# Layer-norm variance, LRU gate and weight-split scheduling in the conformer/LRU mixing stage

A Trainium2 kernel in raw Bass, reviewed for correctness before it was run.

## The reference

~~~python
import jax, jax.numpy as jnp
from jax import lax
import numpy as np
D_MODEL = 1024
BATCH = 1
SEQ = 512
DEPTH = 1
DEC_BATCH = 8
DEC_SEQ = 4
PAST_LEN = 4096
PAGE_SIZE = 128
D_RNN = D_MODEL
N_LRU_BLOCKS = 16
LRU_BLOCK = D_RNN // N_LRU_BLOCKS
LRU_CONV_W = 4
LRU_C = 8.0
D_CONV = D_MODEL
CONF_CONV_W = 31
N_EXPERTS = 16
N_GROUPS = 4
EXPERTS_PER_GROUP = N_EXPERTS // N_GROUPS
TOP_K = 2
D_EXPERT = D_MODEL // 2
N_IN = 2 * D_RNN + 2 * D_CONV + 2 * D_MODEL
SPLITS = [D_RNN, 2 * D_RNN, 2 * D_RNN + D_CONV, 2 * D_RNN + 2 * D_CONV, 2 * D_RNN + 2 * D_CONV + D_MODEL]
RMS_EPS = 1e-6
LN_EPS = 1e-5
kernel_name = 'hawk_conformer_moe_adaln_step'
def rmsnorm(x, g):
    xf = x.astype(jnp.float32)
    y = xf * lax.rsqrt(jnp.mean(xf * xf, axis=-1, keepdims=True) + RMS_EPS)
    return (y * g.astype(jnp.float32)).astype(x.dtype)
def layernorm(x, g, b):
    xf = x.astype(jnp.float32)
    mu = jnp.mean(xf, axis=-1, keepdims=True)
    xc = xf - mu
    var = jnp.mean(xc * xc, axis=-1, keepdims=True)
    y = xc * lax.rsqrt(var + LN_EPS) * g.astype(jnp.float32) + b.astype(jnp.float32)
    return y.astype(x.dtype)
def causal_dwconv(u, buf, w, b):
    width = w.shape[0]
    full = jnp.concatenate([buf.astype(u.dtype), u], axis=1)
    y = lax.conv_general_dilated(full, w[:, None, :].astype(u.dtype), window_strides=(1,),
                                 padding='VALID', dimension_numbers=('NWC', 'WIO', 'NWC'),
                                 feature_group_count=u.shape[-1])
    return y + b.astype(u.dtype), full[:, -(width - 1):]
def rg_lru(x, h0, start, wa, ba, wx, bx, lam):
    bsz, t_len, ch = x.shape
    f32 = jnp.float32
    xf = x.astype(f32)
    xb = xf.reshape(bsz, t_len, N_LRU_BLOCKS, LRU_BLOCK)
    r = jax.nn.sigmoid(jnp.einsum('bthi,hij->bthj', xb, wa.astype(f32)).reshape(bsz, t_len, ch) + ba.astype(f32))
    i = jax.nn.sigmoid(jnp.einsum('bthi,hij->bthj', xb, wx.astype(f32)).reshape(bsz, t_len, ch) + bx.astype(f32))
    log_a = -LRU_C * r * jax.nn.softplus(-lam.astype(f32))
    a = jnp.exp(log_a)
    mult = jnp.sqrt(-jnp.expm1(2.0 * log_a))
    reset = ((start + jnp.arange(t_len)) == 0)[None, :, None]
    a = jnp.where(reset, 0.0, a)
    mult = jnp.where(reset, 1.0, mult)
    bterm = mult * i * xf
    bterm = bterm.at[:, 0].add(a[:, 0] * h0.astype(f32))
    def comb(left, right):
        a1, b1 = left
        a2, b2 = right
        return a1 * a2, a2 * b1 + b2
    _, h = lax.associative_scan(comb, (a, bterm), axis=1)
    return h.astype(x.dtype), h[:, -1]
def moe(h, w_router, b_router, w_gate, w_up, w_down):
    bsz, t_len, d = h.shape
    hf = h.reshape(bsz * t_len, d)
    logits = hf.astype(jnp.float32) @ w_router.astype(jnp.float32) + b_router.astype(jnp.float32)
    probs = jax.nn.softmax(logits, axis=-1)
    grp_top, _ = lax.top_k(probs.reshape(-1, N_GROUPS, EXPERTS_PER_GROUP), TOP_K)
    grp = jnp.argmax(grp_top.sum(-1), axis=-1)
    in_grp = (jnp.arange(N_EXPERTS) // EXPERTS_PER_GROUP)[None, :] == grp[:, None]
    vals, idx = lax.top_k(jnp.where(in_grp, probs, -1.0), TOP_K)
    wts = vals / jnp.sum(vals, axis=-1, keepdims=True)
    combine = jnp.sum(jax.nn.one_hot(idx, N_EXPERTS, dtype=jnp.float32) * wts[..., None], axis=1)
    out = jnp.zeros(hf.shape, jnp.float32)
    for e in range(N_EXPERTS):
        ye = (jax.nn.silu(hf @ w_gate[e]) * (hf @ w_up[e])) @ w_down[e]
        out = out + combine[:, e:e + 1] * ye.astype(jnp.float32)
    return out.astype(h.dtype).reshape(bsz, t_len, d)
def layer(x, c, start, h0, lru_buf, conf_buf, w_ada, b_ada, g_mix, g_ffn, w_in, b_in,
          lru_conv_w, lru_conv_b, lru_wa, lru_ba, lru_wx, lru_bx, lru_lambda, w_lru_o,
          conf_conv_w, conf_conv_b, conf_ln_g, conf_ln_b, w_conf_o, w_out,
          w_router, b_router, w_gate, w_up, w_down):
    mod = jax.nn.silu(c) @ w_ada + b_ada
    sh1, sc1, gt1, sh2, sc2, gt2 = jnp.split(mod[:, None, :], 6, axis=-1)
    hm = rmsnorm(x, g_mix) * (1.0 + sc1) + sh1
    proj = hm @ w_in + b_in
    u_lru, gate_lru, conf_a, conf_b, bg_lru, bg_conf = jnp.split(proj, SPLITS, axis=-1)
    xc, new_lru_buf = causal_dwconv(u_lru, lru_buf, lru_conv_w, lru_conv_b)
    hseq, h_last = rg_lru(xc, h0, start, lru_wa, lru_ba, lru_wx, lru_bx, lru_lambda)
    out_a = (hseq * jax.nn.gelu(gate_lru)) @ w_lru_o
    glu = conf_a * jax.nn.sigmoid(conf_b)
    dc, new_conf_buf = causal_dwconv(glu, conf_buf, conf_conv_w, conf_conv_b)
    out_b = jax.nn.silu(layernorm(dc, conf_ln_g, conf_ln_b)) @ w_conf_o
    merged = jax.nn.sigmoid(bg_lru) * out_a + jax.nn.sigmoid(bg_conf) * out_b
    x = x + gt1 * (merged @ w_out)
    hf = rmsnorm(x, g_ffn) * (1.0 + sc2) + sh2
    x = x + gt2 * moe(hf, w_router, b_router, w_gate, w_up, w_down)
    return x, h_last, new_lru_buf, new_conf_buf
def setup_inputs(seed: int = 0) -> dict:
    key = jax.random.key(seed)
    ks = jax.random.split(key, 40)
    f32 = jnp.float32
    nrm = lambda k, s, sc: jax.random.normal(k, s, f32) * sc
    a0 = jax.random.uniform(ks[20], (DEPTH, D_RNN), f32, 0.9, 0.999)
    s = a0 ** (1.0 / LRU_C)
    lam = jnp.log(s) - jnp.log1p(-s)
    return {
        'x_prompt': nrm(ks[0], (BATCH, SEQ, D_MODEL), 1.0),
        'x_sample': nrm(ks[1], (DEC_BATCH, DEC_SEQ, D_MODEL), 1.0),
        'state_lru_h': nrm(ks[2], (DEPTH, DEC_BATCH, D_RNN), 0.5),
        'state_lru_conv': nrm(ks[3], (DEPTH, DEC_BATCH, LRU_CONV_W - 1, D_RNN), 1.0),
        'state_conf_conv': nrm(ks[4], (DEPTH, DEC_BATCH, CONF_CONV_W - 1, D_CONV), 1.0),
        'c_prompt': nrm(ks[5], (BATCH, D_MODEL), 1.0),
        'c_sample': nrm(ks[6], (DEC_BATCH, D_MODEL), 1.0),
        'w_ada': nrm(ks[7], (DEPTH, D_MODEL, 6 * D_MODEL), 0.5 * D_MODEL ** -0.5),
        'b_ada': nrm(ks[8], (DEPTH, 6 * D_MODEL), 0.02),
        'g_mix': 1.0 + nrm(ks[9], (DEPTH, D_MODEL), 0.05),
        'g_ffn': 1.0 + nrm(ks[10], (DEPTH, D_MODEL), 0.05),
        'w_in': nrm(ks[11], (DEPTH, D_MODEL, N_IN), D_MODEL ** -0.5),
        'b_in': nrm(ks[12], (DEPTH, N_IN), 0.02),
        'lru_conv_w': nrm(ks[13], (DEPTH, LRU_CONV_W, D_RNN), LRU_CONV_W ** -0.5),
        'lru_conv_b': nrm(ks[14], (DEPTH, D_RNN), 0.02),
        'lru_wa': nrm(ks[15], (DEPTH, N_LRU_BLOCKS, LRU_BLOCK, LRU_BLOCK), LRU_BLOCK ** -0.5),
        'lru_ba': nrm(ks[16], (DEPTH, D_RNN), 0.02),
        'lru_wx': nrm(ks[17], (DEPTH, N_LRU_BLOCKS, LRU_BLOCK, LRU_BLOCK), LRU_BLOCK ** -0.5),
        'lru_bx': nrm(ks[18], (DEPTH, D_RNN), 0.02),
        'lru_lambda': lam,
        'w_lru_o': nrm(ks[19], (DEPTH, D_RNN, D_MODEL), D_RNN ** -0.5),
        'conf_conv_w': nrm(ks[21], (DEPTH, CONF_CONV_W, D_CONV), CONF_CONV_W ** -0.5),
        'conf_conv_b': nrm(ks[22], (DEPTH, D_CONV), 0.02),
        'conf_ln_g': 1.0 + nrm(ks[23], (DEPTH, D_CONV), 0.05),
        'conf_ln_b': nrm(ks[24], (DEPTH, D_CONV), 0.02),
        'w_conf_o': nrm(ks[25], (DEPTH, D_CONV, D_MODEL), D_CONV ** -0.5),
        'w_out': nrm(ks[26], (DEPTH, D_MODEL, D_MODEL), D_MODEL ** -0.5),
        'w_router': nrm(ks[27], (D_MODEL, N_EXPERTS), D_MODEL ** -0.5),
        'b_router': nrm(ks[28], (N_EXPERTS,), 0.01),
        'w_gate': nrm(ks[29], (DEPTH, N_EXPERTS, D_MODEL, D_EXPERT), D_MODEL ** -0.5),
        'w_up': nrm(ks[30], (DEPTH, N_EXPERTS, D_MODEL, D_EXPERT), D_MODEL ** -0.5),
        'w_down': nrm(ks[31], (DEPTH, N_EXPERTS, D_EXPERT, D_MODEL), D_EXPERT ** -0.5),
        'g_final': 1.0 + nrm(ks[32], (D_MODEL,), 0.05),
    }
def reference(x_prompt, x_sample, state_lru_h, state_lru_conv, state_conf_conv, c_prompt, c_sample,
              w_ada, b_ada, g_mix, g_ffn, w_in, b_in, lru_conv_w, lru_conv_b, lru_wa, lru_ba,
              lru_wx, lru_bx, lru_lambda, w_lru_o, conf_conv_w, conf_conv_b, conf_ln_g, conf_ln_b,
              w_conf_o, w_out, w_router, b_router, w_gate, w_up, w_down, g_final):
    xp, xs = x_prompt, x_sample
    hp_list, lcp_list, ccp_list = [], [], []
    hs_list, lcs_list, ccs_list = [], [], []
    for l in range(DEPTH):
        lw = (w_ada[l], b_ada[l], g_mix[l], g_ffn[l], w_in[l], b_in[l], lru_conv_w[l], lru_conv_b[l],
              lru_wa[l], lru_ba[l], lru_wx[l], lru_bx[l], lru_lambda[l], w_lru_o[l],
              conf_conv_w[l], conf_conv_b[l], conf_ln_g[l], conf_ln_b[l], w_conf_o[l], w_out[l],
              w_router, b_router, w_gate[l], w_up[l], w_down[l])
        h0p = jnp.zeros((BATCH, D_RNN), jnp.float32)
        lbp = jnp.zeros((BATCH, LRU_CONV_W - 1, D_RNN), xp.dtype)
        cbp = jnp.zeros((BATCH, CONF_CONV_W - 1, D_CONV), xp.dtype)
        xp, hp, lcp, ccp = layer(xp, c_prompt, 0, h0p, lbp, cbp, *lw)
        xs, hs, lcs, ccs = layer(xs, c_sample, PAST_LEN, state_lru_h[l], state_lru_conv[l],
                                 state_conf_conv[l], *lw)
        hp_list.append(hp); lcp_list.append(lcp); ccp_list.append(ccp)
        hs_list.append(hs); lcs_list.append(lcs); ccs_list.append(ccs)
    y_prompt = rmsnorm(xp, g_final)
    y_sample = rmsnorm(xs, g_final)
    return (y_prompt, y_sample,
            jnp.stack(hp_list), jnp.stack(lcp_list), jnp.stack(ccp_list),
            jnp.stack(hs_list), jnp.stack(lcs_list), jnp.stack(ccs_list))
_drawn_inputs = setup_inputs
def setup_inputs(seed=0):
    import zlib
    import numpy as np
    out = dict(_drawn_inputs(seed))
    spreads = {}
    factors = {'lru_ba': 8.0, 'lru_bx': 6.71, 'conf_conv_b': 6.421, 'conf_ln_b': 8.0}
    for name, (base, spread) in spreads.items():
        noise = np.random.default_rng([zlib.crc32(name.encode()), seed]).standard_normal(out[name].shape)
        drawn = base * np.exp(spread * noise) if base else spread * noise
        out[name] = __import__('jax').numpy.asarray(drawn.astype(out[name].dtype))
    for name, factor in factors.items():
        out[name] = (out[name] * factor).astype(out[name].dtype)
    return out
~~~

## The kernel before

This version passed the check below.

Parts that the change does not touch are left out, as marked.

~~~python
from contextlib import ExitStack
import concourse.bass as bass
from concourse import mybir
F32 = mybir.dt.float32
F32R = mybir.dt.float32r
BF16 = mybir.dt.bfloat16
I32 = mybir.dt.int32
ALU = mybir.AluOpType
ACT = mybir.ActivationFunctionType
AX = mybir.AxisListType.X
P = 128
D = 1024
KC = D // P
TP = 512
NS, TS = 8, 4
TSAMP = NS * TS
T = TP + TSAMP
HALF = T // 2
NSEQ = 1 + NS
TILES = [P, P, P, P, TSAMP]
NT = len(TILES)
GC = 4
GW = GC * P
CT = 32
W3, W30 = 3, 30
NE, NG, EG = 16, 4, 4
DE = D // 2
CAP = P
MORE = (T - 1) // P
AHEAD = 3
EMPTY = 8
RAWS, SLOTS = 4, 4
XGS = 3
UNIT = 2 * D
MAX_OVER = 2 * T * 4 // (4 * P + 1)
RMS_EPS, LN_EPS = 1e-6, 1e-5
assert MORE == 4
R_LCONV, R_H0, R_CW, R_LW = 0, 24, 32, 63
R_CB, R_LNG, R_LNB, R_BA, R_BX, R_LAM, R_GMIX, R_LB, R_BIN = 67, 68, 69, 70, 71, 72, 73, 74, 75
R_BSH, R_BSC, R_C = 81, 82, 83
NVEC = 92
G_U, G_GATE, G_CA, G_CB, G_BL, G_BC = 0, 2, 4, 6, 8, 10
# ... lines 43 to 47 left out
def build(nc, a):
# ... lines 49 to 54 left out
    HW = GW // 2
    PIECE = KC * HW
    with ExitStack() as ctx:
        def sb(name, shape, dt=F32):
            return ctx.enter_context(nc.sbuf_tensor(name, shape, dt))
        def sem(name):
            return ctx.enter_context(nc.semaphore(name))
        with ExitStack() as under:
            under.enter_context(nc.sbuf_tensor("raw_place", [P, 2 * PIECE], F32))
            w_hi = under.enter_context(nc.sbuf_tensor("w_hi", [P, 2, KC, HW], F32R))
            w_lo = under.enter_context(nc.sbuf_tensor("w_lo", [P, 2, KC, HW], F32R))
        with ExitStack() as under:
            under.enter_context(nc.sbuf_tensor("unit_raw_place", [P, RAWS * UNIT], F32))
            slot_a = under.enter_context(nc.sbuf_tensor("slot_a", [P, 2, UNIT], F32R))
        ring_a = sb("ring_a", [P, 6 * PIECE])
        with ExitStack() as under:
            z_hi = under.enter_context(nc.sbuf_tensor("z_hi", [P, KC, T], F32R))
        with ExitStack() as under:
            slot_c = under.enter_context(nc.sbuf_tensor("slot_c", [P, SLOTS - 1, 2, UNIT], F32R))
        region_c = sb("region_c", [P, 13080])
        with ExitStack() as under:
            hm_hi = under.enter_context(nc.sbuf_tensor("hm_hi", [P, KC, T], F32R))
            z_lo = under.enter_context(nc.sbuf_tensor("z_lo", [P, KC, T], F32R))
        with ExitStack() as under:
            under.enter_context(nc.sbuf_tensor("x1_place", [P, 4352 + NT * D], F32))
            xgt_lo = under.enter_context(nc.sbuf_tensor("xgt_lo", [P, KC, P], F32R))
            hot = under.enter_context(nc.sbuf_tensor("hot", [P, T], F32R))
        region_b = sb("region_b", [P, 12288])
        with ExitStack() as under:
            hm_lo = under.enter_context(nc.sbuf_tensor("hm_lo", [P, KC, T], F32R))
        with ExitStack() as under:
            under.enter_context(nc.sbuf_tensor("xg_place", [P, 2 * D], F32))
            xgt_hi = under.enter_context(nc.sbuf_tensor("xgt_hi", [P, KC, P], F32R))
            under.enter_context(nc.sbuf_tensor("act_place", [P, DE], F32))
            act_hi = under.enter_context(nc.sbuf_tensor("act_hi", [P, DE // P, P], F32R))
            under.enter_context(nc.sbuf_tensor("yb_place", [P, 4 * D], F32))
            act_lo = under.enter_context(nc.sbuf_tensor("act_lo", [P, DE // P, P], F32R))
# ... lines 92 to 104 left out
        CH = 4 * GW
# ... lines 106 to 194 left out
        ps = ctx.enter_context(nc.psum_tensor("ps", [P, 8, 512], F32))
        mod_scr = nc.dram_tensor("mod_scr", (NSEQ, 6 * D), F32, kind="Internal").ap()
        hf_scr = nc.dram_tensor("hf_scr", (T, D), F32, kind="Internal").ap()
        acc_scr = nc.dram_tensor("acc_scr", (T + CAP, D), F32, kind="Internal").ap()
# ... lines 199 to 229 left out
        raw_full = [sem(f"raw_full{s}") for s in range(2)]
        w_hi_ok = sem("w_hi_ok")
        w_lo_ok = sem("w_lo_ok")
        ada_in = [sem(f"ada_in{b}") for b in range(4)]
        ada_more = [sem(f"ada_more{c}") for c in range(2)]
# ... lines 235 to 277 left out
        pair_dve = sem("pair_dve")
        conv_new = sem("conv_new")
        prod_ok = sem("prod_ok")
        prod_used = sem("prod_used")
        conv_ok = sem("conv_ok")
        tap_ok = sem("tap_ok")
        dc_ok = sem("dc_ok")
        us_ok = sem("us_ok")
        xc_ok = sem("xc_ok")
        sp_exp = sem("sp_exp")
        sp_ask = sem("sp_ask")
        sp_ok = sem("sp_ok")
        t_ok = sem("t_ok")
        fall_ok = sem("fall_ok")
        sqrt_ok = sem("sqrt_ok")
        decay_ok = sem("decay_ok")
        z_ok = sem("z_ok")
        last_tr = sem("last_tr")
        last_sb = sem("last_sb")
        cent_ok = sem("cent_ok")
        sq_ok = sem("sq_ok")
        ln_ok = sem("ln_ok")
        dc_summed = sem("dc_summed")
        sn_ok = sem("sn_ok")
        merged_ok = sem("merged_ok")
        mod_store = sem("mod_store")
        bc_in = sem("bc_in")
        bc2_in = sem("bc2_in")
        x1_in = sem("x1_in")
        out_ps = sem("out_ps")
        x1_ok = sem("x1_ok")
        hf_dve = sem("hf_dve")
        hf_sum = sem("hf_sum")
        hf_store = [sem(f"hf_store{s}") for s in range(2)]
        hft_tr = sem("hft_tr")
        hft_act = sem("hft_act")
        hft_dve = sem("hft_dve")
        lg_ps = sem("lg_ps")
        exp_ask = sem("exp_ask")
        exp_ok = sem("exp_ok")
        sel_ok = sem("sel_ok")
        rank_ps = sem("rank_ps")
        mb_ok = sem("mb_ok")
# ... lines 321 to 352 left out
        fin_ok = sem("fin_ok")
        outs_done = sem("outs_done")
        last_out = sem("last_out")
        hrow_out = sem("hrow_out")
        y_out = [sem(f"y_out{s}") for s in range(2)]
        def cols(w, g):
            return w[0].rearrange("(k p) n -> p k n", p=P)[:, :, g * GW:(g + 1) * GW]
        source = {"in": a["w_in"], "co": a["w_conf_o"], "lo": a["w_lru_o"]}
        piece_of = {key_n: n for n, key_n in enumerate(stream)}
        x_p, x_s = a["x_prompt"][0], a["x_sample"].rearrange("s t d -> (s t) d")
        def x_rows(t):
            return x_s if t == NT - 1 else x_p[t * P:(t + 1) * P, :]
        work = []
        for g in (G_CA, G_CB, G_CA + 1, G_CB + 1, G_U, G_U + 1, G_GATE, G_GATE + 1):
            work += [("in", g, m) for m in range(GC)]
            if g == G_GATE + 1:
                work += [("mean", 0, 0)]
        for h, w in ((0, "co"), (1, "co"), (0, "lo"), (1, "lo")):
            g = (G_BC if w == "co" else G_BL) + h
            for m in range(GC):
                work += [("in", g, m)]
                if (h, w, m) == (0, "co", 1):
                    work += [("var", 0, 0)]
                    work += [(x, 0, c) for c in range(2) for x in ("r", "i")]
                if (h, w, m) == (0, "co", 2):
                    work += [(x, 0, c) for c in range(2, GC) for x in ("r", "i")]
                if (h, w) == (1, "co") and m >= 2:
                    work += [(x, 1, c) for c in range(2 * m - 4, 2 * m - 2) for x in ("r", "i")]
            for m in range(GC):
                work += [(w, h, m)]
        by_act = [w[0] not in ("co", "lo") for w in work]
        place = {w: n for n, w in enumerate(work)}
        ada_after = {3 + c: c for c in range(2 * KC)}
        ada_done = 4 * KC
        units = []
        for e in range(NE + 1):
            if e < NE:
                units += [(w, e, c) for w in ("gate", "up") for c in range(2)]
            if e:
                units += [("down", e - 1, c) for c in range(2)]
        unit_no = {x: n for n, x in enumerate(units)}
        def hi_slot(n):
            return slot[n % SLOTS][:, 0, :]
        def lo_slot(n):
            return slot[n % SLOTS][:, 1, :]
        def raw_slot(n):
            return unit_raw[(n + 2) % RAWS]
        def last_use(n):
            kind, g, c = stream[n]
            return place[(kind, g, 2 * c + 1)]
        split_after = {}
        for q in range(2, len(split_at)):
            at = max([last_use(split_at[q - 2])] + [last_use(m) for m in range(split_at[q] - 1) if m not in split_no])
            split_after.setdefault(at, []).append(q)
        def bank(n):
            return 4 if n == 2 else 2 * (n % 2)
        def pair(n):
            return ps[:, bank(n):bank(n) + 2, 0:HALF]
        def drained(eng, n):
            if n < 0:
# ... lines 413 to 440 left out
        LAST_DMAS = (1 + NS) + (1 + NS)
        block = ctx.enter_context(nc.Block())
        @block.sync
        def _(sp):
            def load(n):
                kind, g, c = stream[n]
                if n >= 2:
                    if n - 2 in split_no:
                        sp.wait_ge(w_lo_ok, split_no[n - 2] + 1)
                    else:
                        sp.wait_ge(pairs, last_use(n - 2) + 1)
                sp.dma_start(raw[n % 2], source[kind][0].rearrange("(k p) n -> p k n", p=P)
                             [:, :, g * GW + c * HW:g * GW + (c + 1) * HW]).then_inc(raw_full[n % 2], 16)
            def load_ada(b):
# ... lines 455 to 535 left out
            sp.dma_start(wo[0], cols(a["w_out"], 0)).then_inc(wo_full[0], 16)
            sp.wait_ge(w_lo_ok, len(split_at))
            sp.dma_start(wo[1], cols(a["w_out"], 1)).then_inc(wo_full[1], 16)
            sp.wait_ge(pairs, place[("in", G_BL + 1, GC - 1)] + 1)
# ... lines 540 to 543 left out
            sp.dma_start(a["hs"][0], last_h[TS:TS * NS + 1:TS, :]).then_inc(hrow_out, 16)
            sp.wait_ge(pairs, len(work))
            for t in range(NT):
                sp.dma_start(x1[0:TILES[t], t, :], x_rows(t)).then_inc(x1_in, 16)
# ... lines 548 to 567 left out
            for n in range(RAWS, len(units)):
                load_unit(n)
            sp.wait_ge(unit_lo, len(units))
            sp.wait_ge(ov_ok, 1)
            n_over = sp.value_load(ovt[0:1, MAX_OVER:MAX_OVER + 1], min_val=0, max_val=MAX_OVER)
            with sp.If(n_over > 0):
                sp.wait_ge(unit_used, len(units))
                with sp.Fori(0, n_over) as k:
                    e = sp.value_load(ovt[0:1, bass.ds(k, 1)], min_val=0, max_val=NE - 1)
# ... lines 577 to 597 left out
        def _(pool):
# ... lines 599 to 607 left out
            g.memset(ones_b[:, :], 1.0)
            g.memset(ones[:, :], 1.0).then_inc(consts, 1)
            g.memset(sct[:, :, :], 0.0).then_inc(zeroed, 1)
            for w in gate_w:
# ... lines 612 to 635 left out
            def gate_glu(k):
                n = place[("in", G_CB + k // GC, k % GC)]
                pool.wait_ge(pair_act, sum(by_act[:n + 1]))
                g.tensor_tensor(glu[:, k, W30:], glu[:, k, W30:], sg[:, k % 2, :], ALU.mult).then_inc(conv_ok, 1)
            def split_lo(q):
                pool.wait_ge(w_hi_ok, q + 1)
                g.tensor_tensor(w_lo[:, q % 2], raw[split_at[q] % 2], w_hi[:, q % 2].bitcast(F32), ALU.subtract)\
                 .then_inc(w_lo_ok, 1)
            def products(k):
                pool.wait_ge(conv_ok, k + 1)
# ... lines 646 to 652 left out
            def add_block(k):
# ... lines 654 to 656 left out
                g.tensor_tensor(dc_sum, dc[:, 0, :] if k == 1 else dc_sum, dc[:, k, :], ALU.add).then_inc(dc_summed, 1)
            split_lo(0)
            pool.wait_ge(ada_k, KC)
            for b in bias_t[1:]:
                ins = g.memset(b, 0.0)
            ins.then_inc(zeroed, 1)
            split_lo(1)
            pool.wait_ge(hm_lo_ok, KC)
            g.memset(glu[:, :, 0:W30], 0.0).then_inc(conv_new, 1)
            split_lo(2)
            split_lo(3)
            pool.wait_ge(states_in, 16)
            gate_glu(0)
            products(0)
            gate_glu(1)
            split_lo(4)
            gate_glu(2)
            split_lo(5)
            gate_glu(3)
            products(1)
            split_lo(6)
            products(2)
            split_lo(7)
            gate_glu(4)
            split_lo(8)
            gate_glu(5)
            products(3)
            gate_glu(6)
            split_lo(9)
            gate_glu(7)
            pool.wait_ge(y_clear, 16 * (KC - 1))
            g.memset(u[:, :, 0:W3], 0.0).then_inc(us_ok, 1)
            products(4)
            for k in range(1, 4):
                add_block(k)
            split_lo(10)
            split_lo(11)
            products(5)
            add_block(4)
            split_lo(12)
            split_lo(13)
            products(6)
            add_block(5)
            split_lo(14)
            split_lo(15)
            products(7)
            add_block(6)
            add_block(KC - 1)
            for q in range(16, len(split_at)):
                split_lo(q)
            for t in range(NT):
                n = TILES[t]
                pool.wait_ge(hf_dve, t + 1)
                if t == 0:
                    pool.wait_ge(bc_in, 16 * 6)
                if t < NT - 1:
                    hk = hf[0:n, t % 2, :].rearrange("p (k q) -> p k q", k=KC)
                    g.tensor_tensor(hk, hk, sh2_bc[0:n, t // 4, :].rearrange("p (q k) -> p k q", k=KC), ALU.add)\
                     .then_inc(hf_sum, 1)
                pool.wait_ge(hf_sum, t + 1)
                g.dma_start(hf_scr[t * P:t * P + n, :], hf[0:n, t % 2, :]).then_inc(hf_store[t % 2], 16)
            pool.wait_ge(hf_store[0], 16 * 3)
            pool.wait_ge(hf_store[1], 16 * 2)
            def gather(e, s):
                g.indirect_dma_start(out=xg[s], out_offset=None, in_=hf_scr,
                                     in_offset=bass.IndirectOffsetOnAxis(ap=idx_i[:, e:e + 1], axis=0),
                                     bounds_check=T - 1, oob_is_err=False)\
                 .then_inc(xg_full[s], 16)
            def store(e, s):
                if e:
# ... lines 727 to 769 left out
        def _(act):
# ... lines 771 to 793 left out
            def split_hi(q):
                n = split_at[q]
                act.wait_ge(raw_full[n % 2], 16 * (n // 2 + 1))
                if q >= 2:
                    act.wait_ge(pairs, last_use(split_at[q - 2]) + 1)
                s_.activation(w_hi[:, q % 2], raw[n % 2], ACT.Copy).then_inc(w_hi_ok, 1)
            xt_copy(0)
            split_hi(0)
# ... lines 802 to 819 left out
            def drain(n):
                kind, g, m = work[n]
                act.wait_ge(pairs, n + 1)
                if kind == "in":
# ... lines 824 to 837 left out
                    else:
                        if m == 0 and g == G_BL + 1:
                            act.wait_ge(merged_ok, GC)
                        elif m == 0 and g != G_BC:
                            act.wait_ge(pair_dve, GC if g == G_BC + 1 else 2 * GC)
                        ins = s_.activation(two(bg[m]), pair(n), ACT.Sigmoid, bias=bias)
                elif kind == "r":
# ... lines 845 to 855 left out
            def squares():
                act.wait_ge(last_tr, 1)
                for k in range(KC):
                    act.wait_ge(cent_ok, k // GC + 1)
                    s_.activation(ln_sq[:, k, :], dc[:, k, :], ACT.Square).then_inc(sq_ok, 1)
            def first_taps(k):
                act.wait_ge(conv_ok, k + 1)
# ... lines 863 to 871 left out
            taps_after = {6: 1, 8: 2, 10: 3, 13: 4, 17: 5, 20: 6, 22: 7}
            def decay(g):
                act.wait_ge(sp_ok, 1)
                if g:
# ... lines 876 to 882 left out
                s_.activation(tt, tt, ACT.Sqrt).then_inc(sqrt_ok, 1)
                s_.activation(xc, xc, ACT.Identity, bias=ones[:, 0:1], scale=-1.0).then_inc(decay_ok, 1)
            act.wait_ge(consts, 4)
            for n in range(len(work)):
                if not by_act[n]:
                    for q in split_after.get(n, ()):
                        split_hi(q)
                    continue
                kind, g, m = work[n]
                if (kind, g, m) == ("in", G_BC, 0):
                    squares()
                if (kind, g, m) == ("in", G_BC, 3):
                    for k in range(KC):
                        act.wait_ge(ln_ok, k + 1)
                        s_.activation(dc[:, k, :], dc[:, k, :], ACT.Silu, bias=rt[:, k, R_LNB:R_LNB + 1],
                                      scale=rt[:, k, R_LNG:R_LNG + 1]).then_inc(sn_ok, 1)
                drain(n)
                for q in split_after.get(n, ()):
                    split_hi(q)
                if n in taps_after:
                    first_taps(taps_after[n])
                if (kind, g, m) == ("in", G_BL, 1):
                    act.wait_ge(pairs, place[("co", 1, GC - 1)] + 1)
                    for h in range(2):
                        act.wait_ge(z_ok, h + 1)
                        hs = slice(h * GC, (h + 1) * GC)
                        s_.activation(z_hi[:, hs], z[:, hs], ACT.Copy).then_inc(z_hi_ok, 1)
                if (kind, g, m) in (("in", G_BC, GC - 1), ("i", 1, GC - 1)):
                    act.wait_ge(pair_act, sum(by_act[:n + 1]))
                    decay(int(kind == "i"))
            def unit_high(n):
                act.wait_ge(unit_full[(n + 2) % RAWS], 16 * (n // RAWS + 1))
                if n >= SLOTS:
                    act.wait_ge(unit_used, n - SLOTS + 1)
                elif n >= 2:
                    act.wait_ge(out_ps, 2 * NT)
                s_.activation(hi_slot(n), raw_slot(n), ACT.Copy).then_inc(unit_hi, 1)
            def hft_half(t):
                n = TILES[t]
                act.wait_ge(hft_tr, t + 1)
                if t >= 2:
                    act.wait_ge(lg_ps, t - 1)
                s_.activation(hft[:, t % 2, 4:KC, 0:n],
                              ps[:, 5, :].rearrange("p (k c) -> p k c", k=4)[:, :, 0:n], ACT.Copy).then_inc(hft_act, 1)
            for t in range(NT):
                n = TILES[t]
                act.wait_ge(x1_ok, t + 1)
                if t:
                    act.wait_ge(ssq_ok, NT + t)
                s_.activation(yb[0:n, 1, :], x1[0:n, t, :], ACT.Square, accum_out=ssq[0:n, t:t + 1]).then_inc(ssq_ok, 1)
                if t:
# ... lines 934 to 964 left out
            def next_high():
                nonlocal ahead
                if ahead < len(units):
                    unit_high(ahead)
                    ahead += 1
            rows_high(0)
            for e in range(NE):
# ... lines 972 to 982 left out
                if e:
                    next_high()
            act.wait_ge(unit_used, len(units))
            act.wait_ge(w_slot_ok, NE)
            s_.activation(row_hi.rearrange("p (h n) -> p h n", h=2), ps[:, 5:7, :], ACT.Copy,
# ... lines 988 to 1005 left out
        def _(pe):
            mm, tr = nc.tensor.matmul, nc.tensor.transpose
            pe.wait_ge(consts, 3)
            def ada(b_, k, w):
                for j in range(4):
                    ins = mm(ps[CT * j:CT * (j + 1), b_, :], sct[:, k, :], w[:, j * GW:(j + 1) * GW],
                             start=(k == 0), stop=(k == KC - 1))
                ins.then_inc(ada_k, 1)
# ... lines 1014 to 1041 left out
            def first_part(n, k0, k1):
                kind, g, m = work[n]
                q = split_no[piece_of[(kind, g, m // 2)]]
                pe.wait_ge(w_lo_ok, q + 1)
                for k in range(k0, k1):
                    pe.wait_ge(hm_lo_ok, k + 1)
                    for w, xs in ((w_hi, (hm_hi, hm_lo)), (w_lo, (hm_hi,))):
                        for x in xs:
                            for h in range(2):
                                ins = mm(ps[:, bank(n) + h, 0:HALF], w[:, q % 2, k, (m % 2) * P:(m % 2 + 1) * P],
                                         x[:, k, h * HALF:(h + 1) * HALF], start=(k == 0 and w is w_hi and x is hm_hi),
                                         stop=(k == KC - 1 and w is w_lo))
                if k1 == KC:
                    ins.then_inc(pairs, 1)
# ... lines 1056 to 1078 left out
            def chunk(n, w, m, rhs):
                for k in range(KC):
                    pe.wait_ge(sn_ok, k + 1)
                    for h in range(2):
                        ins = mm(ps[:, bank(n) + h, 0:HALF], w[:, k, m * P:(m + 1) * P],
                                 rhs[:, k, h * HALF:(h + 1) * HALF], start=(k == 0), stop=(k == KC - 1))
                return ins
            def chunk_split(n, q, m, x_hi, x_lo):
                for k in range(KC):
                    if x_hi is z_hi and k % GC == 0:
                        pe.wait_ge(z_lo_ok, k // GC + 1)
                    for w, xs in ((w_hi, (x_hi, x_lo)), (w_lo, (x_hi,))):
                        for x in xs:
                            for h in range(2):
                                ins = mm(ps[:, bank(n) + h, 0:HALF], w[:, q % 2, k, m * P:(m + 1) * P],
                                         x[:, k, h * HALF:(h + 1) * HALF], start=(k == 0 and w is w_hi and x is x_hi),
                                         stop=(k == KC - 1 and w is w_lo))
                return ins
            def rows_out(src, cols0, n, done):
# ... lines 1098 to 1100 left out
            for n, (kind, g, m) in enumerate(work):
                if n < 3:
                    continue
                if kind in ("in", "co", "lo"):
                    f = piece_of[(kind, g, m // 2)]
                    if f in split_no:
                        pe.wait_ge(w_lo_ok, split_no[f] + 1)
                    else:
                        pe.wait_ge(raw_full[f % 2], 16 * (f // 2 + 1))
# ... lines 1110 to 1113 left out
                        ins = chunk_split(n, split_no[f], m % 2, z_hi, z_lo)
                    else:
                        ins = chunk(n, raw[f % 2], m % 2, dc)
                    ins.then_inc(pairs, 1)
                elif kind in ("r", "i"):
                    drained(pe, n - 2)
                    pe.wait_ge(xc_ok, g * GC + m + 1)
                    for h in range(2):
                        ins = mm(ps[:, bank(n) + h, 0:HALF], gate_w[kind == "i"][:, g * GC + m, :],
                                 xc[:, m, h * HALF:(h + 1) * HALF], start=True, stop=True)
                    ins.then_inc(pairs, 1)
                elif kind == "mean":
                    drained(pe, n - 2)
                    pe.wait_ge(dc_summed, KC - 1)
                    for h in range(2):
                        ins = mm(ps[:, bank(n) + h, 0:HALF], ones[:, :], dc_sum[:, h * HALF:(h + 1) * HALF],
                                 start=True, stop=True)
                    ins.then_inc(pairs, 1)
                    rows_out(glu, TP, 62, 0)
                elif kind == "var":
                    drained(pe, n - 2)
                    for k in range(KC):
                        pe.wait_ge(sq_ok, k + 1)
                        for h in range(2):
                            ins = mm(ps[:, bank(n) + h, 0:HALF], ones[:, :], ln_sq[:, k, h * HALF:(h + 1) * HALF],
                                     start=(k == 0), stop=(k == KC - 1))
                    ins.then_inc(pairs, 1)
                    pe.wait_ge(last_sb, 1)
                    rows_out(u, TP, 35, 1)
                if (kind, g, m) == ("in", G_U, GC - 1):
                    pe.wait_ge(bd_in, 16 * 6)
                if n in ada_after:
                    if n == 3:
                        drained(pe, 2)
                    ada_next(ada_after[n])
                if (kind, g, m) == ("lo", 0, 0):
                    pe.wait_ge(last_sb, 2)
                    rows_out(hlast, 0, 33, 2)
            drained(pe, len(work) - 1)
            drained(pe, len(work) - 2)
            pe.wait_ge(merged_ok, KC)
            def w_out_samples():
                pe.wait_ge(x1_half, 2 * NT - 5)
                for k in range(KC):
                    for j in range(4):
                        ins = mm(ps[TSAMP * j:TSAMP * (j + 1), 0, 0:2 * P], merged[:, k, TP:], wo[j // 2]
                                 [:, k, (j % 2) * 2 * P:(j % 2 + 1) * 2 * P], start=(k == 0), stop=(k == KC - 1))
                ins.then_inc(out_ps, 2)
            def w_out(t):
# ... lines 1163 to 1166 left out
                for h in range(2):
# ... lines 1168 to 1171 left out
                    for k in range(KC):
                        ins = mm(ps[0:n, j % 4, :], merged[:, k, t * P:t * P + n], wo[h][:, k, :],
                                 start=(k == 0), stop=(k == KC - 1))
                    ins.then_inc(out_ps, 1)
# ... lines 1176 to 1185 left out
            def logits(t):
# ... lines 1187 to 1189 left out
                for k in range(KC):
                    ins = mm(ps[0:n, 6, t * NE:(t + 1) * NE], hft[:, t % 2, k, 0:n], wr[:, k, :],
                             start=(k == 0), stop=(k == KC - 1))
                ins.then_inc(lg_ps, 1)
# ... lines 1194 to 1201 left out
            def keep_busy(b, count):
                for _ in range(count):
                    mm(ps[:, b, 0:P], ones_b[:, :], ones_b[:, :], start=True, stop=True)
            logits(NT - 2)
            hf_turn(NT - 1)
# ... lines 1207 to 1209 left out
            for t in range(NT + 1):
                for q in range(min(t, NT - 1) + 1):
                    last = q == min(t, NT - 1)
                    w = tri if last and t < NT else ones_b
                    ins = mm(ps[:, 7, t * NE:(t + 1) * NE], w[:, :], sel_b[:, q, :], start=(q == 0), stop=last)
            ins.then_inc(rank_ps, 1)
            def index(e, s):
# ... lines 1217 to 1220 left out
                for t in range(NT):
                    ins = mm(ps[:, 7, 256:256 + c], mb[:, s, t, :], tok6[:, t, e, 0:c], start=(t == 0), stop=(t == NT - 1))
                ins.then_inc(idx_ps, 1)
            def weigh_first():
                pe.wait_ge(idx_cp, 1)
                pe.wait_ge(wt_ok, 1)
                for t in range(NT):
                    ins = mm(ps[:, 7, 258:261], mb[:, 0, t, :], tok6[:, t, 0, 2:5], start=(t == 0), stop=(t == NT - 1))
                ins.then_inc(wt_ps, 1)
            pe.wait_ge(tok_ok, 1)
# ... lines 1231 to 1345 left out
        def _(dve):
# ... lines 1347 to 1425 left out
            def conformer(k):
# ... lines 1427 to 1447 left out
                v.tensor_scalar(dc[:, k, TP:], dc[:, k, TP:], rt[:, k, R_CB:R_CB + 1], None, ALU.add).then_inc(dc_ok, 1)
            def lru_conv(k):
                m = k % GC
                n = place[("in", G_U + k // GC, k % GC)]
# ... lines 1452 to 1492 left out
                v.tensor_tensor(zz, zz, rec, ALU.mult).then_inc(z_ok, 1)
            def last_rows(i, n, bank_rows):
                dve.wait_ge(last_tr, i + 1)
                dst = (last_glu, last_u, last_h)[i]
                if i == 2:
                    dve.wait_ge(z_ok, 2)
                for h in range(2):
                    ins = v.tensor_copy(dst[0:n, h * 512:(h + 1) * 512], ps[0:n, 4 + h, :])
                ins.then_inc(last_sb, 1)
            dve.wait_ge(conv_new, 1)
            for k in range(KC):
                conformer(k)
                if k in (1, 4):
                    mod_finish(1 + k // 4)
            n = place[("mean", 0, 0)]
            dve.wait_ge(pair_act, sum(by_act[:n + 1]))
            for h in range(2):
                hs = slice(h * GC, (h + 1) * GC)
                v.tensor_tensor(dc[:, hs], dc[:, hs], ln_mean.unsqueeze(1).to_broadcast([P, GC, T]), ALU.subtract)\
                 .then_inc(cent_ok, 1)
            last_rows(0, 62, 0)
            dve.wait_ge(mod_store, 16 * 8)
            for k in range(GC):
                lru_conv(k)
            n = place[("var", 0, 0)]
            dve.wait_ge(pair_act, sum(by_act[:n + 1]))
            ch.link(v.reciprocal(ln_rstd, ln_rstd))
            for k in range(KC):
                v.tensor_tensor(dc[:, k, :], dc[:, k, :], ln_rstd, ALU.mult).then_inc(ln_ok, 1)
            def gated(w, h, m):
                n = place[(w, h, m)]
                k = h * GC + m
                dve.wait_ge(pairs, n + 1)
                act_n = place[("in", (G_BC if w == "co" else G_BL) + h, m)]
                dve.wait_ge(pair_act, sum(by_act[:act_n + 1]))
                if w == "co":
                    if k == 0:
                        dve.wait_ge(last_tr, 2)
                    v.tensor_tensor(two(merged[:, k, :]), pair(n), two(bg[m]), ALU.mult).then_inc(pair_dve, 1)
                else:
                    v.tensor_tensor(two(bg[m]), pair(n), two(bg[m]), ALU.mult).then_inc(pair_dve, 1)
                    drained(dve, n)
                    v.tensor_tensor(merged[:, k, :], merged[:, k, :], bg[m], ALU.add).then_inc(merged_ok, 1)
            lru_1(0)
            gated("co", 0, 0)
            lru_2(0)
            gated("co", 0, 1)
            lru_3(0)
            gated("co", 0, 2)
            lru_4(0)
            gated("co", 0, 3)
            dve.wait_ge(z_ok, 1)
            for k in range(GC, KC):
                lru_conv(k)
            last_rows(1, 35, 1)
            lru_1(1)
            gated("co", 1, 0)
            lru_2(1)
            gated("co", 1, 1)
            lru_3(1)
            gated("co", 1, 2)
            lru_4(1)
            gated("co", 1, 3)
            for h in range(2):
                dve.wait_ge(z_hi_ok, h + 1)
                hs = slice(h * GC, (h + 1) * GC)
                v.tensor_tensor(z_lo[:, hs], z[:, hs], z_hi[:, hs].bitcast(F32), ALU.subtract).then_inc(z_lo_ok, 1)
            for h in range(2):
                for m in range(GC):
# ... lines 1562 to 1567 left out
            def unit_low(n):
                dve.wait_ge(unit_hi, n + 1)
                v.tensor_tensor(lo_slot(n), raw_slot(n), hi_slot(n).bitcast(F32), ALU.subtract).then_inc(unit_lo, 1)
            def residual_samples():
                dve.wait_ge(out_ps, 2 * NT)
# ... lines 1573 to 1650 left out
            ch.link(v.tensor_reduce(r[0], lg, AX, ALU.max))
            v.tensor_tensor(lg, lg, c16(r[0]), ALU.subtract).then_inc(exp_ask, 1)
            dve.wait_ge(exp_ok, 1)
            quad = lg.rearrange("p t (g e) -> p (t g) e", e=EG)
# ... lines 1655 to 1718 left out
            def rows_low(e):
                dve.wait_ge(xgt_act, e + 1)
                v.tensor_tensor(xgt_lo[:, :, :], ps[:, 2:4, :].rearrange("p b (k c) -> p (b k) c", k=4),
                                xgt_hi[:, :, :].bitcast(F32), ALU.subtract).then_inc(xgt_dve, 1)
            def hidden(e):
                dve.wait_ge(unit_used, unit_no[("up", e, 1)] + 1)
                dve.wait_ge(silu_ok, e + 1)
                v.tensor_tensor(act_g, act_g, ps[:, 1, :], ALU.mult).then_inc(h_ok, 1)
            def hidden_low(e):
                dve.wait_ge(ht_ok, e + 1)
                v.tensor_tensor(act_lo[:, :, :], ps[:, 4, :].rearrange("p (k c) -> p k c", k=DE // P),
                                act_hi[:, :, :].bitcast(F32), ALU.subtract).then_inc(ht_lo_ok, 1)
            behind = 2
            def next_low():
# ... lines 1733 to 1793 left out
            with dve.If(n_over > 0):
                with dve.Fori(0, n_over) as k:
                    e = dve.value_load(ovt[0:1, bass.ds(k, 1)], min_val=0, max_val=NE - 1)
                    v.tensor_scalar(ovkey[:, :], key[:, :, bass.ds(e, 1)].rearrange("p t o -> p (t o)"),
                                    ovt_f[:, 1, bass.ds(k, 1)], None, ALU.subtract).then_inc(ov_key, 1)
                    v.tensor_copy(tok_ov[:, :, :], tok6[:, :, bass.ds(e, 1), :].rearrange("p t o c -> p t (o c)"))
                    dve.wait_ge(ov_key, k + 1)
# ... lines 1801 to 1849 left out
_ROWS = ['state_lru_conv', 'state_lru_h', 'conf_conv_w', 'lru_conv_w', 'conf_conv_b', 'conf_ln_g', 'conf_ln_b',
         'lru_ba', 'lru_bx', 'lru_lambda', 'g_mix', 'lru_conv_b', 'b_in']
_INS = ['x_prompt', 'x_sample', 'state_conf_conv', 'w_ada', 'b_ada', 'g_ffn', 'w_in', 'lru_wa', 'lru_wx', 'w_lru_o', 'w_conf_o', 'w_out', 'w_router', 'b_router', 'w_gate', 'w_up', 'w_down', 'g_final']
_OUTS = [('yp', (1, 512, 1024)), ('ys', (8, 4, 1024)), ('hp', (1, 1, 1024)), ('lcp', (1, 1, 3, 1024)),
         ('ccp', (1, 1, 30, 1024)), ('hs', (1, 8, 1024)), ('lcs', (1, 8, 3, 1024)), ('ccs', (1, 8, 30, 1024))]
def kernel(**inputs):
# ... lines 1856 to 1860 left out
    for name in _INS:
        x = _np.ascontiguousarray(inputs[name])
        arrays[f"in_{name}"] = x
        aps[name] = nc.dram_tensor(f"in_{name}", x.shape, mybir.dt.from_np(x.dtype), kind="ExternalInput").ap()
    for name, shape in _OUTS:
        aps[name] = nc.dram_tensor(f"out_{name}", shape, F32, kind="ExternalOutput").ap()
    def feed(name, x):
        arrays[f"in_{name}"] = x = _np.ascontiguousarray(x)
        aps[name] = nc.dram_tensor(f"in_{name}", x.shape, mybir.dt.from_np(x.dtype), kind="ExternalInput").ap()
# ... lines 1870 to 1879 left out
~~~

## The change

The change shortens the stretch around the layer norm. The eight squared chunks are summed on the Vector engine, so the variance needs one matmul per half instead of eight. The second weight piece of the conformer branch gate is split on Vector rather than on Pool, and Pool splits the first piece before its last block addition. The work list now runs the variance after the third branch-gate chunk and the last two LRU gate pairs after the first conformer output chunk, so that PE has work while Vector finishes normalising and convolving.

~~~diff
--- before.py
+++ after.py
@@ -295,8 +295,9 @@
         last_tr = sem("last_tr")
         last_sb = sem("last_sb")
         cent_ok = sem("cent_ok")
         sq_ok = sem("sq_ok")
+        sq_summed = sem("sq_summed")
         ln_ok = sem("ln_ok")
         dc_summed = sem("dc_summed")
         sn_ok = sem("sn_ok")
         merged_ok = sem("merged_ok")
@@ -370,17 +371,17 @@
         for h, w in ((0, "co"), (1, "co"), (0, "lo"), (1, "lo")):
             g = (G_BC if w == "co" else G_BL) + h
             for m in range(GC):
                 work += [("in", g, m)]
-                if (h, w, m) == (0, "co", 1):
+                if (h, w, m) == (0, "co", 2):
                     work += [("var", 0, 0)]
                     work += [(x, 0, c) for c in range(2) for x in ("r", "i")]
-                if (h, w, m) == (0, "co", 2):
-                    work += [(x, 0, c) for c in range(2, GC) for x in ("r", "i")]
                 if (h, w) == (1, "co") and m >= 2:
                     work += [(x, 1, c) for c in range(2 * m - 4, 2 * m - 2) for x in ("r", "i")]
             for m in range(GC):
                 work += [(w, h, m)]
+                if (h, w, m) == (0, "co", 0):
+                    work += [(x, 0, c) for c in range(2, GC) for x in ("r", "i")]
         by_act = [w[0] not in ("co", "lo") for w in work]
         place = {w: n for n, w in enumerate(work)}
         ada_after = {3 + c: c for c in range(2 * KC)}
         ada_done = 4 * KC
@@ -700,10 +701,11 @@
             split_lo(14)
             split_lo(15)
             products(7)
             add_block(6)
+            split_lo(16)
             add_block(KC - 1)
-            for q in range(16, len(split_at)):
+            for q in range(18, len(split_at)):
                 split_lo(q)
             for t in range(NT):
                 n = TILES[t]
                 pool.wait_ge(hf_dve, t + 1)
@@ -906,11 +908,11 @@
                     for h in range(2):
                         act.wait_ge(z_ok, h + 1)
                         hs = slice(h * GC, (h + 1) * GC)
                         s_.activation(z_hi[:, hs], z[:, hs], ACT.Copy).then_inc(z_hi_ok, 1)
-                if (kind, g, m) in (("in", G_BC, GC - 1), ("i", 1, GC - 1)):
+                if (kind, g, m) in (("i", 0, GC - 1), ("i", 1, GC - 1)):
                     act.wait_ge(pair_act, sum(by_act[:n + 1]))
-                    decay(int(kind == "i"))
+                    decay(g)
             def unit_high(n):
                 act.wait_ge(unit_full[(n + 2) % RAWS], 16 * (n // RAWS + 1))
                 if n >= SLOTS:
                     act.wait_ge(unit_used, n - SLOTS + 1)
@@ -1131,13 +1133,12 @@
                     ins.then_inc(pairs, 1)
                     rows_out(glu, TP, 62, 0)
                 elif kind == "var":
                     drained(pe, n - 2)
-                    for k in range(KC):
-                        pe.wait_ge(sq_ok, k + 1)
-                        for h in range(2):
-                            ins = mm(ps[:, bank(n) + h, 0:HALF], ones[:, :], ln_sq[:, k, h * HALF:(h + 1) * HALF],
-                                     start=(k == 0), stop=(k == KC - 1))
+                    pe.wait_ge(sq_summed, 1)
+                    for h in range(2):
+                        ins = mm(ps[:, bank(n) + h, 0:HALF], ones[:, :], ln_sq[:, 0, h * HALF:(h + 1) * HALF],
+                                 start=True, stop=True)
                     ins.then_inc(pairs, 1)
                     pe.wait_ge(last_sb, 1)
                     rows_out(u, TP, 35, 1)
                 if (kind, g, m) == ("in", G_U, GC - 1):
@@ -1510,16 +1511,25 @@
                 hs = slice(h * GC, (h + 1) * GC)
                 v.tensor_tensor(dc[:, hs], dc[:, hs], ln_mean.unsqueeze(1).to_broadcast([P, GC, T]), ALU.subtract)\
                  .then_inc(cent_ok, 1)
             last_rows(0, 62, 0)
+            dve.wait_ge(w_hi_ok, 18)
+            v.tensor_tensor(w_lo[:, 1], raw[split_at[17] % 2], w_hi[:, 1].bitcast(F32), ALU.subtract)\
+             .then_inc(w_lo_ok, 1)
+            dve.wait_ge(sq_ok, KC)
+            ch.link(v.tensor_tensor(ln_sq[:, 0:4], ln_sq[:, 0:4], ln_sq[:, 4:8], ALU.add))
+            ch.link(v.tensor_tensor(ln_sq[:, 0:2], ln_sq[:, 0:2], ln_sq[:, 2:4], ALU.add))
+            v.tensor_tensor(ln_sq[:, 0], ln_sq[:, 0], ln_sq[:, 1], ALU.add).then_inc(sq_summed, 1)
             dve.wait_ge(mod_store, 16 * 8)
-            for k in range(GC):
+            for k in range(2):
                 lru_conv(k)
             n = place[("var", 0, 0)]
             dve.wait_ge(pair_act, sum(by_act[:n + 1]))
             ch.link(v.reciprocal(ln_rstd, ln_rstd))
             for k in range(KC):
                 v.tensor_tensor(dc[:, k, :], dc[:, k, :], ln_rstd, ALU.mult).then_inc(ln_ok, 1)
+            for k in range(2, GC):
+                lru_conv(k)
             def gated(w, h, m):
                 n = place[(w, h, m)]
                 k = h * GC + m
                 dve.wait_ge(pairs, n + 1)
~~~

## The check

The check is the build for the chip, then a run in the instruction-level simulator with its race detector on. The run must end, and the outputs must be finite and agree with the reference within bounds. The ways it can end:

A. it passes
B. a data race: two accesses to the same memory (SBUF, PSUM or DRAM) that nothing orders, a PSUM bank conflict among them
C. a semaphore race: a wait that different increments can meet, or an increment or clear that is not ordered with a wait and can change what the wait sees
D. deadlock or hang: instructions wait on each other for ever, whether the build finds the cycle, the simulator stops, or the run times out
E. NaN or inf turns up in an output or on the way
F. wrong values: finite, but they differ from the reference by more than the check allows
G. a read of memory that was never written or still holds another tile's data, or an access out of bounds
H. the build refuses the kernel: no space, an operand or instruction that the hardware rules do not allow, or a check of the builder such as low-precision accumulation
I. the chip stops the program with an error

## The review, before the run

The listing leaves out `stream`, `split_at`, the rest of `drained` and the bodies of `lru_1` to `lru_4`. Their meaning is inferred below from the visible uses.

**New positions in `work`.** mean is 32, `("in", G_BC, 0..2)` are 33–35 and var is 36. r0, i0, r1, i1 are 37–40, and `("in", G_BC, 3)` is 41. `("co",0,0)` is 42, r2, i2, r3, i3 are 43–46, and `("co",0,1)` is 47. Previously all eight r/i items came before `("co",0,0)`.

**Shared counter `w_lo_ok`.** Pool now increments it for q = 0..16, Vector for 17, and Pool again from 18.
- 16 before 17: `split_lo(16)` precedes `add_block(KC - 1)`, whose `dc_summed` gates mean. Vector reaches its split only after mean has been drained.
- 17 before 18: the split precedes `sq_summed` on Vector, and PE's var waits for `sq_summed`. Piece 20 (q = 18) reuses the raw slot of unsplit piece 18, so its load waits for `("co",0,1)`, which is after var.
- `load(19)` waits for count 18, which now covers Vector's read of raw slot 1.

This is safe.

**Early `split_lo(16)`.** It needs `split_hi(16)`, which ACT issues at item 29. That needs `load(16)`, which waits for count 15, already supplied by Pool. There is no cycle.

**`ln_sq`.** ACT writes it and Vector waits `sq_ok, KC`. The in-place tree is chained with `ch.link`, and PE waits `sq_summed, 1`. Chunk 0 then holds the full sum, and `start=True, stop=True` in each bank is right. The change in summation order is harmless.

**First half of the reordered list.** r0 and r1 need `xc_ok` 1 and 2, which come before Vector's wait for var. The Silu loop at item 41 needs `ln_ok` 1..8, which now come before `lru_conv(2)`. `("co",0,0)` needs `sn_ok`, which that loop supplies. This part flows.

**PSUM pairs after `("co",0,0)`.** This is the place that deserves the least trust. `bank(n)` alternates, so items 42 and 44 share banks 0 and 1. For r and i, PE executes `drained(pe, n - 2)`.
- r2 (43) waits for item 41, which ACT drains. That is fine.
- i2 (44) waits for item 42, `("co",0,0)`. This is not a `by_act` item, so its drain is the `pair_dve` increment in `gated("co", 0, 0)`.

Vector's order is unchanged: `lru_1(0)`, `gated("co", 0, 0)`, `lru_2(0)`, and so on. `lru_1(0)` is the first recurrence stage over the four-chunk half. It must consume either the sigmoid gates of that half or the output of `decay(0)`. Its operands `tt` and `xc` are handled as whole halves, as in `s_.activation(tt, tt, ACT.Sqrt)`.

`decay(0)` is now issued at `("i", 0, GC - 1)`, item 46, after that drain. Either source requires i2 and i3.

The cycle is therefore:
1. PE holds at i2 until `pair_dve` reaches 1.
2. Vector can increment `pair_dve` only after `lru_1(0)`.
3. `lru_1(0)` waits for i3 or for `decay(0)`.
4. Both come after i2 on PE.

ACT waits for `pairs` at i2. Each engine runs its own stream in order, as the Trainium skill's "Trainium Architecture — The Big Picture" describes, so Vector cannot step past `lru_1(0)`.

In the old order, i3 was 44 and `("co",0,0)` was 46. No gate matmul waited for a Vector drain, so the same Vector sequence was harmless. The second half keeps its r/i items before `("co",1,0)` and stays safe. Calling `gated("co", 0, 0)` before `lru_1(0)` would break the cycle.

The only escape is an `lru_1` that needs nothing after r2, which its place at the head of the recurrence makes unlikely.

**Smaller doubt.** `bg[2]` is now written before var rather than after it. If it overlays `u` or `ln_sq`, that would be a race. `bg[0]` and `bg[1]` were already written that early, so this is less likely.

Chances: A 13%, B 5%, C 3%, D 74%, E 1%, F 2%, G 1%, H 1%, I 0%.

Forecast: D.

## The result

The version deadlocked.

~~~text
DeadlockException: Deadlock detected!
simulate(): machine quiescent with 17 timeline(s) still parked — deadlock:
  core 0 I-1258: parked on SemWait { wait: SyncWait { sync_type: semaphore, id: 157, ant_name: Some("pairs"), wait_mode: sem_ge_imm, wait_value: Some(45), wait_reg: None }, receive_overhead_ns: 8 }
  core 0 I-1260: parked on DeviceAcquire { device: Engine { engine: Activation, component: WAIT_STAGE }, role: OTHER, parts: DeviceParts { mask: 65535, mode: 0 } }
  core 0 I-189: parked on SemWait { wait: SyncWait { sync_type: semaphore, id: 157, ant_name: Some("pairs"), wait_mode: sem_ge_imm, wait_value: Some(48), wait_reg: None }, receive_overhead_ns: 0 }
  core 0 I-4089: parked on SemWait { wait: SyncWait { sync_type: semaphore, id: 159, ant_name: Some("pair_dve"), wait_mode: sem_ge_imm, wait_value: Some(1), wait_reg: None }, receive_overhead_ns: 12 }
  core 0 I-732: parked on SemWait { wait: SyncWait { sync_type: semaphore, id: 102, ant_name: Some("w_hi_ok"), wait_mode: sem_ge_imm, wait_value: Some(19), wait_reg: None }, receive_overhead_ns: 35 }
  core 0 I-734: parked on DeviceAcquire { device: Engine { engine: Pool, component: WAIT_STAGE }, role: OTHER, parts: DeviceParts { mask: 65535, mode: 0 } }
  core 0 I-736: parked on DeviceAcquire { device: Engine { engine: Pool, component: WAIT_STAGE }, role: OTHER, parts: DeviceParts { mask: 65535, mode: 0 } }
  core 0 I-738: parked on DeviceAcquire { device: Engine { engine: Pool, component: WAIT_STAGE }, role: OTHER, parts: DeviceParts { mask: 65535, mode: 0 } }
  core 0 I-740: parked on DeviceAcquire { device: Engine { engine: Pool, component: WAIT_STAGE }, role: OTHER, parts: DeviceParts { mask: 65535, mode: 0 } }
  core 0 I-742: parked on DeviceAcquire { device: Engine { engine: Pool, component: WAIT_STAGE }, role: OTHER, parts: DeviceParts { mask: 65535, mode: 0 } }
  core 0 I-744: parked on DeviceAcquire { device: Engine { engine: Pool, component: WAIT_STAGE }, role: OTHER, parts: DeviceParts { mask: 65535, mode: 0 } }
  core 0 I-746: parked on DeviceAcquire { device: Engine { engine: Pool, component: WAIT_STAGE }, role: OTHER, parts: DeviceParts { mask: 65535, mode: 0 } }
  core 0 I-748: parked on DeviceAcquire { device: Engine { engine: Pool, component: WAIT_STAGE }, role: OTHER, parts: DeviceParts { mask: 65535, mode: 0 } }
  core 0 I-8317: parked on SemWait { wait: SyncWait { sync_type: semaphore, id: 158, ant_name: Some("pair_act"), wait_mode: sem_ge_imm, wait_value: Some(46), wait_reg: None }, receive_overhead_ns: 7 }
[cut]
~~~

## The repair

A later version passed the same check. Against the failing version:

~~~diff
--- before.py
+++ after.py
@@ -1537,20 +1537,20 @@
                 dve.wait_ge(pair_act, sum(by_act[:act_n + 1]))
                 if w == "co":
                     if k == 0:
                         dve.wait_ge(last_tr, 2)
                     v.tensor_tensor(two(merged[:, k, :]), pair(n), two(bg[m]), ALU.mult).then_inc(pair_dve, 1)
                 else:
                     v.tensor_tensor(two(bg[m]), pair(n), two(bg[m]), ALU.mult).then_inc(pair_dve, 1)
                     drained(dve, n)
                     v.tensor_tensor(merged[:, k, :], merged[:, k, :], bg[m], ALU.add).then_inc(merged_ok, 1)
+            gated("co", 0, 0)
             lru_1(0)
-            gated("co", 0, 0)
             lru_2(0)
             gated("co", 0, 1)
             lru_3(0)
             gated("co", 0, 2)
             lru_4(0)
             gated("co", 0, 3)
             dve.wait_ge(z_ok, 1)
             for k in range(GC, KC):
                 lru_conv(k)
~~~

## Why

**The fault.** The change moves the last two LRU gate pairs of the first half behind the first conformer output chunk on PE. It leaves Vector's calls in the old order, `lru_1(0)` and then `gated("co", 0, 0)`.

**Positions.** Eight groups of four chunks fill items 0–31, and mean is 32. `("in", G_BC, 0..2)` are 33–35, var is 36, r0, i0, r1, i1 are 37–40, and `("in", G_BC, 3)` is 41. Then `("co",0,0)` is 42, r2, i2, r3, i3 are 43–46, and `("co",0,1)` is 47.

**Code order and the cycle.**
- PE issues item 42, then r2, then i2. Before i2 it runs `drained(pe, n - 2)` with n = 44, so it waits for item 42 to leave its banks. `bank(n)` gives 0 for both 42 and 44. Item 42 is a `co` item, so Vector drains it with the first `pair_dve` increment. The message shows `pair_dve` with `wait_value: Some(1)`.
- Vector issues `lru_1(0)` first. The only increment that could raise `pair_dve` to 1 is in the call after it. The message shows a wait for `pair_act` 46. Items 0–41 are 42 ACT-drained items, item 42 is not one, and items 43–46 make 46. So this wait is for the drain of i3.
- ACT drains in list order. `drain(44)` waits for `pairs` 45, which the message shows. PE cannot provide it, because i2 has not been issued.

PE holds i2 until Vector runs `gated`. Vector sits in front of `gated` until ACT has drained i3. ACT waits for PE's i2.

**Bystanders.** The wait for `pairs` 48 is for item 47, behind the stuck point. The wait for `w_hi_ok` 19 is Pool's `split_lo(18)`, whose high half ACT has not reached. The `WAIT_STAGE` lines queue behind such waits.

**Why it passed before.** In the old list i3 was item 44 and `("co",0,0)` was 46. All gate pairs of the first half therefore preceded the first item that Vector drains, so calling `lru_1(0)` first did not hold up any of them.

**The repair.** The whole repair calls `gated("co", 0, 0)` before `lru_1(0)`.
- Its waits are `pairs` 43, `pair_act` 34 (through `("in", G_BC, 0)`, item 33) and `last_tr` 2. PE and ACT supply all three before i2.
- `pair_dve` then reaches 1 and PE issues i2. r3 and i3 wait for items 43 and 44, which ACT drains, and for `xc_ok` 4; Vector calls `lru_conv(3)` before either `gated` or `lru_1(0)`.
- ACT brings `pair_act` to 46 and `lru_1(0)` starts.

This is a cure: no wait is dropped, and the drain that protects the shared banks stays. The repair leaves the rest of the change as it was, and the later version passed. So the summed squares, the Vector-side split of piece 17 and the moved `decay` did not cause this deadlock.

**What is not settled.** The body of `lru_1` is left out, so the placement of the 46 wait rests on counting. `pair_dve` had not reached 1, and the wait in `gated("co", 0, 0)` itself is for 34. ACT's own wait for 46, before `decay(0)`, comes after its `drain(46)`, and ACT is still held at `drain(44)`. The message is cut after 14 of its 17 timelines and gives no source lines.

## On a chip

It would hang on a chip too, ending in an execution timeout, because the cycle is made of the kernel's own semaphore waits. This rests on the code and on the Trainium skill's "Debugging Trainium Hangs", which lists unsatisfiable semaphore waits among the causes of kernel hangs; no chip run is shown.

## The review in hindsight

The review was right in cause and letter. The deciding step was asking who drains each item that PE waits for: "i2 (44) waits for item 42, `("co",0,0)`. This is not a `by_act` item, so its drain is the `pair_dve` increment in `gated("co", 0, 0)`". It then set that against Vector's unchanged call order. It also named the repair that later passed.

It left open whether `lru_1(0)` waits for i3 or for `decay(0)`. The body is left out, but the run points to i3: the wait shown is for `pair_act` 46, which is i3's drain. The review noted that both sources need i3, so the conclusion did not depend on the choice.

The smaller doubt about `bg[2]` being written before var is answered by the repaired version, which keeps that order and passes.

## What to carry to other kernels

When items move in a work list that several engines walk, recheck every engine whose own sequence is written out by hand and did not move. For each wait to reuse a bank, find which item used it last, which engine drains that item, and what that engine must finish first in its own order. If the path leads back to a later item on the waiting engine, it is a deadlock. If the drain does not itself need that work, move the drain ahead of it, keep the wait, and trace the waits again.
